# A change to a kernel

A Trainium2 kernel in Tile. Each change is traced through the code before it is run; then its result is given, and at the end why.

## The inputs

From the reference program:

~~~python
D_MODEL = 1024
BATCH = 1
SEQ = 512
DEPTH = 2
N_A = DEPTH // 2
N_B = DEPTH - N_A
HG_HEADS = 8
HG_EXPAND = 128
HG_FDIM = HG_HEADS * HG_EXPAND
HG_HEAD_V = D_MODEL // HG_HEADS
HG_CHUNK = 64
DA_HEADS = 8
DA_HEAD_DIM = D_MODEL // (2 * DA_HEADS)
DA_V_DIM = 2 * DA_HEAD_DIM
DA_QDIM = DA_HEADS * 2 * DA_HEAD_DIM
DA_VDIM_TOTAL = DA_HEADS * DA_V_DIM
Q_BLOCK = 128
REL_BUCKETS = 32
REL_MAX_DIST = 128
D_FF = 2816
CONV_W = 3
EPS = 1e-6
kernel_name = 'yoco_hgrn2_diffattn_convffn'
_drawn_inputs = setup_inputs
def setup_inputs(seed: int = 0) -> dict:
    key = jax.random.key(seed)
    ks = jax.random.split(key, 22)
    def nrm(k, shape, scale):
        return jax.random.normal(k, shape, jnp.float32) * scale
    def gain(k, shape):
        return 1.0 + nrm(k, shape, 0.02)
    D = D_MODEL
    return {
        'x': nrm(ks[0], (BATCH, SEQ, D), 1.0),
        'a_w_in': nrm(ks[1], (N_A, D, 3 * HG_FDIM + HG_HEADS * HG_HEAD_V), D ** -0.5),
        'a_w_out': nrm(ks[2], (N_A, HG_HEADS * HG_HEAD_V, D), (HG_HEADS * HG_HEAD_V) ** -0.5),
        'a_gnorm': gain(ks[3], (N_A, HG_HEADS * HG_HEAD_V)),
        'a_lb_logits': nrm(ks[4], (N_A + 1, HG_FDIM), 0.5),
        'b_w_q': nrm(ks[5], (N_B, D, DA_QDIM), D ** -0.5),
        'b_w_o': nrm(ks[6], (N_B, DA_VDIM_TOTAL, D), DA_VDIM_TOTAL ** -0.5),
        'b_lam_q1': nrm(ks[7], (N_B, DA_HEAD_DIM), 0.1),
        'b_lam_k1': nrm(ks[8], (N_B, DA_HEAD_DIM), 0.1),
        'b_lam_q2': nrm(ks[9], (N_B, DA_HEAD_DIM), 0.1),
        'b_lam_k2': nrm(ks[10], (N_B, DA_HEAD_DIM), 0.1),
        'b_subln': gain(ks[11], (N_B, DA_V_DIM)),
        'kv_norm': gain(ks[12], (D,)),
        'kv_w': nrm(ks[13], (D, DA_QDIM + DA_VDIM_TOTAL), D ** -0.5),
        'rel_table': nrm(ks[14], (REL_BUCKETS, DA_HEADS), 0.5),
        'norm_mix': gain(ks[15], (DEPTH, D)),
        'norm_ffn': gain(ks[16], (DEPTH, D)),
        'ffn_w_up': nrm(ks[17], (DEPTH, D, 2 * D_FF), D ** -0.5),
        'ffn_conv_w': nrm(ks[18], (DEPTH, CONV_W, 2 * D_FF), CONV_W ** -0.5),
        'ffn_conv_b': nrm(ks[19], (DEPTH, 2 * D_FF), 0.02),
        'ffn_w_down': nrm(ks[20], (DEPTH, D_FF, D), D_FF ** -0.5),
        'final_norm': gain(ks[21], (D,)),
    }
def setup_inputs(seed=0):
    import zlib
    import numpy as np
    out = dict(_drawn_inputs(seed))
    spreads = {}
    factors = {'a_gnorm': 4.178,
     'b_lam_k1': 24.272,
     'b_lam_q2': 21.912,
     'b_lam_k2': 33.955,
     'b_subln': 24.53,
     'kv_norm': 4.083,
     'norm_ffn': 2.907,
     'final_norm': 7.537,
     'b_lam_q1': 8.0,
     'ffn_conv_b': 2.777}
    for name, (base, spread) in spreads.items():
        noise = np.random.default_rng([zlib.crc32(name.encode()), seed]).standard_normal(out[name].shape)
        drawn = base * np.exp(spread * noise) if base else spread * noise
        out[name] = __import__('jax').numpy.asarray(drawn.astype(out[name].dtype))
    for name, factor in factors.items():
        out[name] = (out[name] * factor).astype(out[name].dtype)
    return out
~~~

## The kernel

This version passes the check below. Parts that the changes do not touch are left out, as marked.

~~~python
import math
from collections import deque
from contextlib import ExitStack
import numpy as np
import concourse.bass as bass
import concourse.tile as tile
from concourse import mybir
from concourse._compat import with_exitstack
F32 = mybir.dt.float32
F32R = mybir.dt.float32r
I32 = mybir.dt.int32
AF = mybir.ActivationFunctionType
ALU = mybir.AluOpType
AX = mybir.AxisListType
PSUM = bass.MemoryType.PSUM
P = 128
T = 512
D = 1024
KD = D // P
NH = 8
DFF = 2816
KF = DFF // P
EPS = 1e-6
KB, QB = 6, 3
ORDERED = {mybir.EngineType.PE, mybir.EngineType.DVE, mybir.EngineType.Activation, mybir.EngineType.Pool}
U0, U1, U2, U3 = 8, 2, 3, 1
PIECES = {0: 1, 1: 3, 3: 6, 6: 8}
WARM = 8
FILL = 152
class Trunk:
    def __init__(self, tc, a, o):
        self.tc, self.nc, self.a, self.o = tc, tc.nc, a, o
    def enter(self, ctx):
        tc = self.tc
        self.cp = ctx.enter_context(tc.tile_pool(name="const", bufs=1))
        self.wp = ctx.enter_context(tc.tile_pool(name="weights", bufs=3))
        self.xp = ctx.enter_context(tc.tile_pool(name="xsplit", bufs=2 * KD))
        self.sp = ctx.enter_context(tc.tile_pool(name="small", bufs=2))
        self.dp = ctx.enter_context(tc.tile_pool(name="scratch", bufs=1, space=bass.MemoryType.DRAM))
    def const(self, shape, name, src=None, dt=F32):
        t = self.cp.tile(shape, dt, tag=name, name=name)
        if src is not None:
            self.nc.sync.dma_start(t, src)
        return t
    def split(self, x, hi, lo, gain=None):
        nc = self.nc
        if gain is None:
            i = nc.scalar.copy(hi, x)
            j = nc.vector.tensor_tensor(lo, x, hi.bitcast(F32), ALU.subtract)
        else:
            i = nc.scalar.activation(hi, x, AF.Identity, scale=gain)
            j = nc.vector.scalar_tensor_tensor(lo, x, gain, hi.bitcast(F32), ALU.mult, ALU.subtract)
        self.last = (i.ins, j.ins)
    def x_split(self, n, g, pool=None):
        pool = pool or self.xp
        g = None if g is None else self.gain(g, n)
        hi = pool.tile([P, T], F32R, tag="xs", name=f"xh{n}", bufs=2 * KD)
        lo = pool.tile([P, T], F32R, tag="xs", name=f"xl{n}", bufs=2 * KD)
        self.split(self.x[n], hi, lo, g)
        return hi, lo
    def stage(self, src, width=1024, gain=None, k0=0, cols=P):
        st = self.wp.tile([P, 1024], F32, tag="wst", name="wst", bufs=3)
        dst = st[:, :width]
        if len(src.shape) == 3:
            dst = dst.rearrange("p (n k) -> p n k", n=src.shape[1])
        self.nc.sync.dma_start(dst, src)
        if gain is not None:
            n = width // cols
            w = st[:, :width].rearrange("p (k c) -> p k c", k=n)
            g = self.gains[:, gain, k0:k0 + n].unsqueeze(2).broadcast_to([P, n, cols])
            self.nc.gpsimd.tensor_tensor(w, w, g, ALU.mult)
        return st
    def weight_tiles(self):
        return (self.wp.tile([P, 1024], F32R, tag="whi", name="whi"),
                self.wp.tile([P, 1024], F32R, tag="wlo", name="wlo"))
    def weight_split(self, st, width=1024):
        hi, lo = self.weight_tiles()
        self.split(st[:, :width], hi[:, :width], lo[:, :width])
        return hi, lo
    def weights(self, src, width=1024):
        return self.weight_split(self.stage(src, width), width)
    def mm3(self, out, s, m, start, stop):
        mm = self.nc.tensor.matmul
        mm(out, s[0], m[0], start=start, stop=False)
        mm(out, s[0], m[1], start=False, stop=False)
        mm(out, s[1], m[0], start=False, stop=stop)
    def banks(self, ctx, name, **tags):
        self.ps = ctx.enter_context(self.tc.tile_pool(name=f"ps_{name}", bufs=1, space=PSUM, reuse_waits="tile"))
        self.tags = tags
    def bank(self, tag="mm"):
        n, size = self.tags[tag]
        return self.ps.tile([P, size * T], F32, tag=tag, name=tag, bufs=n)
    def proj(self, ps, w, xs, ks, first=0, last=KD - 1):
        hi, lo = w[0], w[1]
        for k in ks:
            j = k - w[2] if len(w) > 2 else k
            c = slice(j * P, (j + 1) * P)
            self.mm3(ps, (hi[:, c], lo[:, c]), xs[k], k == first, k == last)
    def proj_first(self, items, xs, last, between=()):
        for n, (ps, w) in enumerate(items):
            self.proj(ps, w, xs, range(last))
            if n < len(between):
                between[n]()
        for ps, w in items:
            self.proj(ps, w, xs, [last])
    def norm_steps(self, acc, name, tag):
        got = []
        return (lambda: got.append(self.sums(acc, tag)),
                lambda: got.append(self.rstd(got[0], name, tag))), got
    def sq_add(self, acc, x, first, now=True):
        nc = self.nc
        if first:
            nc.scalar.activation(acc, x, AF.Square)
            return None
        sq = self.sp.tile([P, T], F32, tag="sq", name="sq", bufs=2)
        nc.scalar.activation(sq, x, AF.Square)
        add = lambda engine=nc.vector: engine.tensor_tensor(acc, acc, sq, ALU.add)
        return add() if now else add
    def rsqrt_steps(self, out, ms, n):
        v, sp = self.nc.vector, self.sp
        def tmp(dt=F32):
            return sp.tile([P, 4], dt, tag="rs", name="rs", bufs=18)[:, :n]
        i = tmp(I32)
        steps = [lambda: v.tensor_scalar(i, ms.bitcast(I32), -0.5, float(0x5F3759DF), ALU.mult, ALU.add)]
        def newton(r, rn):
            t, u = tmp(), tmp()
            return [lambda: v.scalar_tensor_tensor(t, r, -0.5, ms, ALU.mult, ALU.mult),
                    lambda: v.tensor_tensor(u, t, r, ALU.mult),
                    lambda: v.scalar_tensor_tensor(rn, u, 1.5, r, ALU.add, ALU.mult)]
# ... lines 130 to 135 left out
    def rsqrt(self, out, ms, n):
        for step in self.rsqrt_steps(out, ms, n):
            step()
    def sums(self, acc, tag, chunks=range(4)):
        ss = self.bank(tag)
        for c in chunks:
            self.nc.tensor.matmul(ss[:, c:c + 1], acc[:, c * P:(c + 1) * P], self.ones[:, 0:1], start=True, stop=True)
        return ss
    def by_column(self, out, col):
        self.nc.tensor.transpose(out, col.broadcast_to([P, P]), self.ident)
    def rms(self, ss, name, n=D):
        nc, sp = self.nc, self.sp
        ms = sp.tile([P, 4], F32, tag="rms", name=f"rms_{name}")
        nc.vector.tensor_scalar(ms, ss[:, 0:4], 1.0 / n, EPS, ALU.mult, ALU.add)
        rc = sp.tile([P, 4], F32, tag="rcol", name=f"rcol_{name}")
        self.rsqrt(rc, ms, 4)
        return rc
    def rows(self, rc, name, tag):
        rb_ps = self.bank(tag)
        for c in range(4):
            self.by_column(rb_ps[:, c * P:(c + 1) * P], rc[:, c:c + 1])
        rb = self.sp.tile([P, T], F32, tag="rbc", name=f"rbc_{name}")
        self.nc.scalar.copy(rb, rb_ps)
        return rb
    def rstd(self, ss, name, tag):
        rc = self.rms(ss, name)
        return self.rows(rc, name, tag), rc
    def setup(self):
        nc, a = self.nc, self.a
        self.gains = self.cp.tile([P, 7, KD], F32, tag="gains", name="gains")
        nc.scalar.dma_start(self.gains, a["gains"])
        nc.scalar.preload_act_table_set("sigmoid_and_others")
        self.x = [self.const([P, T], f"x{n}") for n in range(KD)]
        self.ones = self.const([P, P], "ones")
        nc.gpsimd.memset(self.ones, 1.0)
    def setup_rest(self):
        nc, a = self.nc, self.a
        pk = self.cp.tile([P, 497], F32, tag="pack", name="pack")
        nc.scalar.dma_start(pk, a["pack"])
        self.ident = pk[:, 0:128]
        self.lbl = pk[:, 128:144].rearrange("p (r h) -> p r h", r=2)
        self.cw = pk[:, 144:408].rearrange("p (l i n) -> p l i n", l=2, i=3)
        self.cb = pk[:, 408:496].rearrange("p (l n) -> p l n", l=2)
        self.subg = pk[:, 496:497]
        self.mask = self.cp.tile([P, 144], I32, tag="mask", name="mask")
        nc.scalar.dma_start(self.mask, a["c_mask"])
    def gain(self, which, n):
        return self.gains[:, which, n:n + 1]
    def begin(self, xs, acc, products, raw):
# ... lines 185 to 193 left out
        sqs = [acc] + [self.sp.tile([P, T], F32, tag="sq", name="sq", bufs=2) for _ in range(KD - 1)]
        tail = range(max(PIECES), KD)
        def add(n):
            v.tensor_tensor(acc, acc, sqs[n], ALU.add)
# ... lines 198 to 225 left out
    def hgrn(self, xs, acc, on_tile):
        tc, nc, a, sp = self.tc, self.nc, self.a, self.sp
        v, s = nc.vector, nc.scalar
        with ExitStack() as ctx:
            hp = ctx.enter_context(tc.tile_pool(name="hgrn", bufs=1))
            self.banks(ctx, "hgrn", mm=(4, 1), at=(4, 1))
            raw = hp.tile([P, 3, 2 * T], F32, tag="y0", name="raw")
            yt = [None] + [hp.tile([P, 2, T], F32R, tag=f"y{h}", name=f"y{h}") for h in range(3, NH)]
            f_ps, q_ps, g_ps = (self.bank() for _ in range(3))
            rb, rc, w_i = self.begin(xs, acc, (f_ps, q_ps, g_ps), raw)
            yt[0] = hp.tile([P, 3, 2, T], F32R, tag="y0", name="y0")
            ys = [(yt[0][:, h, 0], yt[0][:, h, 1]) for h in range(3)] + [(y[:, 0], y[:, 1]) for y in yt[1:]]
            dl = hp.tile([P, NH], F32, tag="dl", name="dl")
            v.tensor_tensor(dl, self.lbl[:, 0], self.lbl[:, 1], ALU.subtract)
            lb = hp.tile([P, NH], F32, tag="lb", name="lb")
            om = hp.tile([P, NH], F32, tag="om", name="om")
            s.activation(lb, dl, AF.Sigmoid)
            s.activation(om, dl, AF.Sigmoid, scale=-1.0)
            scd = [hp.tile([P, 4, P], F32, tag=f"scd{i}", name=f"scd{i}") for i in range(2)]
            sd = [hp.tile([P, 4, 32], F32, tag=f"sd{i}", name=f"sd{i}") for i in range(2)]
            for t in scd + sd:
                nc.gpsimd.memset(t, 0.0)
            oacc = hp.tile([P, T], F32, tag="oacc", name="oacc")
            def big(tag, name, bufs):
                return hp.tile([P, T], F32, tag=tag, name=name, bufs=bufs)
            def project(n):
                w = self.weights(a["w_fqg"][n])
                ps = self.bank("mm")
                self.proj(ps, w, xs, range(KD))
                return ps
            def values(qt):
                ws = w_i if qt == 0 else [self.weights(a["w_i"][qt, n]) for n in range(2)]
                vt = hp.tile([P, 4, 256], F32, tag="vt", name="vt", bufs=2)
                for j in range(4):
                    ps = self.bank("mm")
                    tk = slice(j * P, (j + 1) * P)
                    for k in range(KD):
                        hi, lo = ws[k // 4]
                        c = slice((k % 4) * 256, (k % 4) * 256 + 256)
                        self.mm3(ps[:, :256], (xs[k][0][:, tk], xs[k][1][:, tk]), (hi[:, c], lo[:, c]),
                                 k == 0, k == KD - 1)
                    s.activation(vt[:, j], ps[:, :256], AF.Identity, scale=rc[:, j:j + 1])
                return vt
            def prep(h, f_ps, q_ps):
# ... lines 270 to 275 left out
                F = big("F", "F", 1)
# ... lines 277 to 283 left out
                r1 = hp.tile([P, 10, P], F32, tag="r1", name="r1", bufs=2)
# ... lines 285 to 292 left out
                suf = hp.tile([P, 2, P], F32, tag="suf", name="suf")
                tot = hp.tile([P, P], F32, tag="tot", name="tot")
# ... lines 295 to 303 left out
                r2 = hp.tile([P, 7, 32, 4], F32, tag="r2", name="r2", bufs=1)
# ... lines 305 to 312 left out
                su2 = hp.tile([P, 2, 32], F32, tag="su2", name="su2")
                tot16 = hp.tile([P, 32], F32, tag="tot16", name="tot16")
# ... lines 315 to 329 left out
                while b < 128:
# ... lines 331 to 339 left out
                    tn = hp.tile([P, n], F32, tag=f"tot{2 * b}", name=f"tot{2 * b}")
# ... lines 341 to 344 left out
            def intra(h, vt, r1, r2, qs, ks, tt):
# ... lines 346 to 373 left out
                kt = hp.tile([P, 3 * P], F32, tag="kt", name="kt")
# ... lines 375 to 378 left out
                S = hp.tile([P, 3, P], F32, tag="S", name="S")
# ... lines 380 to 390 left out
                sd16 = sdt.rearrange("p c (n i o) -> p c i n o", i=4, o=4)
                def put(dst, m, src):
                    m = m.unsqueeze(1).broadcast_to([P, 4] + list(m.shape)[1:])
                    v.copy_predicated(dst, m, src)
# ... lines 395 to 418 left out
            def gate(h, g_ps):
                ge, sg = big("tmp", "ge", 4), big("tmp", "sg", 4)
                v.tensor_tensor(ge, g_ps, rb, ALU.mult)
                s.activation(sg, ge, AF.Sigmoid)
                gg = big("gg", "gg", 2)
                v.tensor_tensor(gg, ge, sg, ALU.mult)
                return gg
            def keep(h, po):
                o = big("o", "o", 2)
                self.sq_add(oacc, po, h == 0)
                s.copy(o, po)
                return o
            def readout(h, o, gg):
                y = big("tmp", "y", 4)
                v.scalar_tensor_tensor(y, o, self.gain(6, h), gg, ALU.mult, ALU.mult)
                self.split(y, *ys[h])
# ... lines 435 to 456 left out
    def residual(self, w_src, ys, kt, on_tile, rb=None, late=False, extra=(), between=(), final=None):
        v = self.nc.vector
        def finish(n, ps):
            if rb is not None:
                t = self.sp.tile([P, T], F32, tag="res", name="res", bufs=1)
                v.tensor_tensor(t, ps, rb(), ALU.mult)
                v.tensor_tensor(self.x[n], self.x[n], t, ALU.add)
            else:
                v.tensor_tensor(self.x[n], self.x[n], ps, ALU.add)
            on_tile(n)
# ... lines 467 to 484 left out
    def last_tile(self, w_src, ys, kt, acc, out):
        nc, v, sp = self.nc, self.nc.vector, self.sp
        ws = []
        for k0 in range(0, kt, 8):
# ... lines 489 to 492 left out
        ps = [self.bank() for _ in range(2)]
        sq = [sp.tile([P, T], F32, tag="sq", name="sq", bufs=2) for _ in range(2)]
        def product(half, ks):
            for k in ks:
                hi, lo = ws[k // 8]
                c = slice(k % 8 * P, k % 8 * P + P)
                self.mm3(ps[half][:, :256], (hi[:, c], lo[:, c]), (ys[k][0][:, t[half]], ys[k][1][:, t[half]]),
                         k == 0, k == kt - 1)
        def scaled(n, c):
            nc.scalar.activation(xg[n][:, c], x[n][:, c], AF.Identity, scale=self.gain(5, n))
        def squares(half):
            c = t[half]
            v.tensor_tensor(x[last][:, c], x[last][:, c], ps[half][:, :256], ALU.add)
            nc.scalar.activation(sq[half][:, c], x[last][:, c], AF.Square)
            scaled(last, c)
        def tmp(dt=F32):
            return sp.tile([P, 4], dt, tag="rs", name="rs", bufs=18)[:, :2]
        def sums(src, half):
            return self.sums(src, "mm", (2 * half, 2 * half + 1))[:, 2 * half:2 * half + 2]
        def factor(half):
# ... lines 513 to 528 left out
        def spread(r):
            both = [self.bank() for _ in range(2)]
            for rb in both:
                for c in range(2):
                    self.by_column(rb[:, c * P:(c + 1) * P], r[:, c:c + 1])
            return both
        def finish(half, rb):
            by_pool = (KD - 2, KD - 1) if half else (KD - 3, KD - 2, KD - 1)
            rs = sp.tile([P, T], F32, tag="rbc", name="rbc_fin")
            nc.scalar.copy(rs[:, :256], rb[1][:, :256])
            y = [self.xp.tile([P, 2, 256], F32, tag="xs", name="fin", bufs=2 * KD) for _ in range(KD // 2)]
            for n in by_pool:
                nc.gpsimd.tensor_tensor(y[n // 2][:, n % 2], xg[n][:, t[half]], rs[:, :256], ALU.mult)
            for n in range(by_pool[0]):
                v.tensor_tensor(y[n // 2][:, n % 2], xg[n][:, t[half]], rb[0][:, :256], ALU.mult)
            queues = (nc.sync, nc.scalar if half else nc.sync)
            for n in range(0, KD, 2):
                queues[n // 2 % 2].dma_start(out[n:n + 2, :, t[half]].rearrange("n p t -> p n t"), y[n // 2])
        with self.tc.manual_schedule(engines=ORDERED):
            xg = [self.xp.tile([P, T], F32, tag="xs", name="xg", bufs=2 * KD) for _ in range(KD)]
# ... lines 549 to 563 left out
    def ffn(self, layer, xs, acc, on_tile, final=None):
        tc, nc, a = self.tc, self.nc, self.a
        v, s = nc.vector, nc.scalar
        with ExitStack() as ctx:
            fp = ctx.enter_context(tc.tile_pool(name=f"ffn{layer}", bufs=1, reuse_waits="tile"))
            self.banks(ctx, f"ffn{layer}", mm=(8, 1))
            hid = [(fp.tile([P, T], F32R, tag=f"hh{j}", name=f"hh{j}"),
                    fp.tile([P, T], F32R, tag=f"hl{j}", name=f"hl{j}")) for j in range(KF)]
            us = [fp.tile([P, T + 2], F32, tag=f"u{i}", name=f"u{i}") for i in range(3)]
            for u in us:
                nc.gpsimd.memset(u[:, 0:2], 0.0)
            count = 0
            def conv(ps, n):
                nonlocal count
                u = us[count % 3]
                count += 1
                w = lambda i: self.cw[:, layer, i, n:n + 1]
                v.tensor_tensor(u[:, 2:], ps, rb, ALU.mult)
                c = fp.tile([P, T], F32, tag="c", name="c", bufs=3)
                s.activation(c, u[:, 2:], AF.Identity, bias=self.cb[:, layer, n:n + 1], scale=w(2))
                v.scalar_tensor_tensor(c, u[:, 1:T + 1], w(1), c, ALU.mult, ALU.add)
                v.scalar_tensor_tensor(c, u[:, 0:T], w(0), c, ALU.mult, ALU.add)
                return c
            def pair(j, pg, pv):
                cg = conv(pg, j)
                s.activation(cg, cg, AF.Silu)
                cv = conv(pv, KF + j)
                v.tensor_tensor(cv, cv, cg, ALU.mult)
                self.split(cv, *hid[j])
            up = a["w_up"][layer]
            first = [(self.bank("mm"), self.weights(up[n])) for n in range(3)]
            steps, got = self.norm_steps(acc, f"f{layer}", "mm")
            self.proj_first(first, xs, KD - 1, (lambda: None,) + steps)
            rb = got[1][0]
            ps3 = self.bank("mm")
            self.proj(ps3, self.weights(up[3]), xs, range(KD))
            pair(0, first[0][0], first[1][0])
            pair(1, first[2][0], ps3)
            for j in range(2, KF):
                pp = []
                for n in (2 * j, 2 * j + 1):
                    ps = self.bank("mm")
                    self.proj(ps, self.weights(up[n]), xs, range(KD))
                    pp.append(ps)
                pair(j, *pp)
            self.residual(a["w_down"][layer], hid, KF, on_tile, final=final)
    def bias_vector(self):
        nc, a = self.nc, self.a
        tab = self.sp.tile([P, T], F32, tag="sq", name="btab", bufs=2)
        nc.scalar.dma_start(tab[0:32, 0:NH + 384], a["rel"])
        u = self.sp.tile([P, T], F32, tag="sq", name="bvec", bufs=2)
        nc.scalar.dma_start(u[0:NH, 0:384], a["c_far"])
        ps = self.bank("at")
        nc.tensor.matmul(ps[:NH, :384], tab[0:32, 0:NH], tab[0:32, NH:NH + 384], start=True, stop=True)
        nc.vector.tensor_tensor(u[0:NH, 0:384], u[0:NH, 0:384], ps[:NH, :384], ALU.subtract)
        once = self.dp.tile([NH, 383], F32, tag="bonce", name="bonce")
        nc.sync.dma_start(once, u[0:NH, 0:383])
        self.bdram = self.dp.tile([NH, P, 383], F32, tag="bdram", name="bdram")
        nc.sync.dma_start(self.bdram, once.unsqueeze(1).broadcast_to([NH, P, 383]))
    def attention(self, xkv, acc, on_tile):
# ... lines 624 to 626 left out
        with ExitStack() as ctx:
            ap = ctx.enter_context(tc.tile_pool(name="attn", bufs=2, reuse_waits="tile"))
            self.banks(ctx, "attn", mm=(2, 1), sc=(4, 1), tp=(1, 1), po=(1, 1))
            def minus_lambda():
                lm = self.sp.tile([64, 4 + FILL], F32, tag="lm", name="lm", bufs=1)[:, :4]
                nc.sync.dma_start(lm, a["lam"])
                pr = self.sp.tile([64, 2], F32, tag="lmp", name="lmp", bufs=1)
# ... lines 634 to 636 left out
                e = self.sp.tile([P, 2], F32, tag="lme", name="lme", bufs=1)
                s.activation(e, pl[:, 0:2], AF.Exp)
                d = self.sp.tile([P, 1], F32, tag="lmd", name="lmd", bufs=1)
                v.tensor_tensor(d, e[:, 1:2], e[:, 0:1], ALU.subtract)
                lam = self.sp.tile([P, 1], F32, tag="lam", name="lam", bufs=1)
                v.tensor_scalar(lam, d, -LAMBDA_INIT, None, ALU.add)
                return lam
            nbs = {}
            def bias(h0):
                nb = nbs[h0 // 2] = ap.tile([P, 2, T], F32, tag="nb", name="nb")
                nc.gpsimd.memset(nb[:, :, 0:256], 0.0)
                rows = self.bdram[h0:h0 + 2]
                nc.sync.dma_start(nb[:, :, 256:T], bass.AP(rows.tensor, rows.offset + P - 1,
                                                           [[382, P], [P * 383, 2], [1, 256]]))
            class Load:
                def __init__(me, src, gain=None, k0=0, cols=P):
                    me.src, me.gain, me.k0, me.cols = src, gain, k0, cols
                def stage(me):
                    me.st = self.stage(me.src, 1024, me.gain, me.k0, me.cols)
                def high(me):
                    me.w = self.weight_tiles()
                    s.copy(me.w[0], me.st)
                def low(me):
                    v.tensor_tensor(me.w[1], me.st, me.w[0].bitcast(F32), ALU.subtract)
            half = KD // 2
            def out_load(m, k0):
                return Load(a["w_o"][2 * m:2 * m + 2, :, k0 * P:(k0 + half) * P].rearrange("n p k -> p n k"))
            K = [[Load(a["w_kq"][2 * h], 2)] for h in range(NH)]
            Q = [[Load(a["w_kq"][2 * h + 1], 3)] for h in range(NH)]
            V = [[Load(a["w_v"][p, hf], 2, 4 * hf, 256) for hf in range(2)] for p in range(NH // 2)]
            O = [[out_load(m, k0) for m in range(KD // 2)] for k0 in (0, half)]
            order = [*K[0], *Q[0], *K[1], *V[0], *Q[1]]
            for p in range(1, NH // 2):
                order += [*K[2 * p], *Q[2 * p], *K[2 * p + 1], *Q[2 * p + 1], *V[p]]
            order += O[0] + O[1]
            staged, ready, lows, live, todo = deque(), deque(), deque(), [], deque(order)
            def stage_next(most=3):
                while todo and len(staged) < most:
                    staged.append(todo.popleft())
                    staged[-1].stage()
            def high_next():
                if staged and len(live) + len(ready) < 3:
                    ready.append(staged.popleft())
                    ready[-1].high()
                    lows.append(ready[-1].low)
            def low_next():
                while lows:
                    lows.popleft()()
            def split_next():
                high_next()
                low_next()
            def take(load):
                low_next()
                assert ready and ready[0] is load
                live.append(ready.popleft())
                return load.w
# ... lines 693 to 696 left out
            ys = [(ap.tile([P, T], F32R, tag=f"yh{h}", name=f"yh{h}", bufs=1),
                   ap.tile([P, T], F32R, tag=f"yl{h}", name=f"yl{h}", bufs=1)) for h in range(NH)]
            lam = minus_lambda()
            bias(0)
            side, chain = deque(), deque()
            def some(most=1):
                for queue, most in ((side, most), (chain, 3)):
                    for _ in range(min(most, len(queue))):
                        queue.popleft()()
            lower, upper = slice(0, 64), slice(64, 128)
            parts = ((lower, upper), (upper, lower))
            kls = [ap.tile([P, 2, T], F32R, tag=f"kl{i}", name=f"kl{i}", bufs=1) for i in range(2)]
            for t in kls:
                for c, (own, other) in enumerate(parts):
                    nc.gpsimd.memset(t[other, c].bitcast(F32), 0.0)
            qs, ks, vs = {}, {}, {}
            def evac(ps, scale=1.0):
                t = ap.tile([P, T], F32, tag="kq", name="kq")
                v.scalar_tensor_tensor(t, ps, scale, rb, ALU.mult, ALU.mult)
                return t
            def queries(h, ps):
                q = evac(ps, -0.125)
                t = qs[h] = ap.tile([P, 2, T], F32R, tag="qs", name="qs")
                for c, (own, other) in enumerate(parts):
                    side.append(lambda c=c, own=own: s.copy(t[own, c], q[own]))
                for c, (own, other) in enumerate(parts):
                    side.append(lambda c=c, own=own, other=other:
                                v.tensor_tensor(t[other, c], q[own], t[own, c].bitcast(F32), ALU.subtract))
            def keys(h, ps):
                k = evac(ps)
                hi = ap.tile([P, 2, T], F32R, tag="kh", name="kh")
                lo = kls[h % 2]
                ks[h] = hi, lo
                def high(c, own, other):
                    s.copy(hi[own, c], k[own])
                    nc.gpsimd.tensor_copy(hi[other, c], k[own])
                for c, (own, other) in enumerate(parts):
                    side.append(lambda c=c, own=own, other=other: high(c, own, other))
                for c, (own, other) in enumerate(parts):
                    side.append(lambda c=c, own=own:
                                v.tensor_tensor(lo[own, c], k[own], hi[own, c].bitcast(F32), ALU.subtract))
            def product(load, done):
                ps, (hi, lo) = self.bank(), take(load)
                for k in range(KD):
                    c = slice(k * P, (k + 1) * P)
                    self.mm3(ps, (hi[:, c], lo[:, c]), xkv[k], k == 0, k == KD - 1)
                    if k == KD - 1:
                        live.remove(load)
                        done(ps)
                    yield k
            def values(p, js):
                if js[0] == 0:
                    for load in V[p]:
                        take(load)
                    vs[p] = ap.tile([P, 4, 256], F32, tag="vt", name="vt")
                for j in js:
                    ps = self.bank()
                    tk = slice(j * P, (j + 1) * P)
                    for k in range(KD):
                        hi, lo = V[p][k // 4].w
                        c = slice((k % 4) * 256, (k % 4) * 256 + 256)
                        self.mm3(ps[:, :256], (xkv[k][0][:, tk], xkv[k][1][:, tk]), (hi[:, c], lo[:, c]),
                                 k == 0, k == KD - 1)
                        if k == KD - 1:
                            s.activation(vs[p][:, j], ps[:, :256], AF.Identity, scale=rc[:, j:j + 1])
                            if j == 3:
                                for load in V[p]:
                                    live.remove(load)
                        if k % 2:
                            yield 4 * (j % 2) + k // 2
            def add(n, ps):
                v.tensor_tensor(self.x[n], self.x[n], ps, ALU.add)
            def out_product(m):
                w = take(O[0][m])
                for n in (2 * m, 2 * m + 1):
                    ps = self.bank()
                    for k in range(half):
                        self.proj(ps, w + (-(n % 2) * half,), ys, [k], 0, half - 1)
                        if k == half - 1:
                            add(n, ps)
                            if n % 2:
                                live.remove(O[0][m])
                        yield n % 2 * half + k
            late = []
            def late_product(m):
                w = take(O[1][m])
                for n in (2 * m, 2 * m + 1):
                    late.append((self.bank("mm" if m else "sc"), w + (half - n % 2 * half,)))
                    for k in range(half, KD - 1):
                        self.proj(*late[n], ys, [k], half, KD - 1)
                        yield n % 2 * half + k - half
            def pair(p):
                yield from product(K[2 * p][0], lambda ps: keys(2 * p, ps))
                yield from product(Q[2 * p][0], lambda ps: queries(2 * p, ps))
                yield from product(K[2 * p + 1][0], lambda ps: keys(2 * p + 1, ps))
                yield from product(Q[2 * p + 1][0], lambda ps: queries(2 * p + 1, ps))
                yield from values(p, range(4))
            def products():
                yield from product(K[1][0], lambda ps: keys(1, ps))
                yield from values(0, (0, 1))
                yield from product(Q[1][0], lambda ps: queries(1, ps))
                yield from values(0, (2, 3))
                for p in range(1, NH // 2):
                    yield from pair(p)
                for m in range(KD // 2):
                    yield from out_product(m)
                for m in range(2):
                    yield from late_product(m)
            work = products()
            def units(n, most=1):
                for _ in range(n):
                    k = next(work, None)
                    if k is None:
                        return
                    if k in (1, 2):
                        stage_next()
                    some(most)
            blocks, heads = {}, {}
            def scores(b):
                h, i = divmod(b, 4)
                if i == 0:
                    heads[h] = [self.sp.tile([P, 2, 4], F32, tag="sums", name="sums"),
                                self.sp.tile([P, 4], F32, tag="r0", name="r0"),
                                self.sp.tile([P, 4], F32, tag="oms", name="oms")]
                n = (i + 1) * P
                oi = slice(i * P, n)
                sc = [self.bank("sc")[:, :n] for c in range(2)]
                st = self.sp.tile([P, 2], F32, tag="stat", name="stat", bufs=4)
                pt = ap.tile([P, 2, T], F32, tag="p", name="p")
                for c in range(2):
                    mm(sc[c], qs[h][:, c, oi], ks[h][0][:, c, 0:n], start=True, stop=False)
                    mm(sc[c], qs[h][:, c, oi], ks[h][1][:, c, 0:n], start=False, stop=True)
                for c in range(2):
                    v.tensor_tensor_reduce(sc[c], sc[c], nbs[h // 2][:, h % 2, T - n:], 1.0, 3e38, ALU.add, ALU.min,
                                           st[:, c:c + 1])
                blocks[b] = pt
                def powers():
                    for c in range(2):
                        s.activation(pt[:, c, :n], sc[c], AF.Exp, bias=st[:, c:c + 1], scale=-1.0,
                                     accum_out=heads[h][0][:, c, i:i + 1])
                return powers
            def weigh(b):
                h, i = divmod(b, 4)
                n = (i + 1) * P
                sums, r0 = heads[h][:2]
                pt = blocks.pop(b)
                r1 = self.sp.tile([P, 2], F32, tag="r1", name="r1", bufs=4)
                v.reciprocal(r1[:, 0:1], sums[:, 1, i:i + 1])
                v.reciprocal(r0[:, i:i + 1], sums[:, 0, i:i + 1])
                v.scalar_tensor_tensor(r1[:, 1:2], sums[:, 0, i:i + 1], r1[:, 0:1], lam, ALU.mult, ALU.mult)
                at = blocks[b] = ap.tile([P, T], F32, tag="at", name="at")
                v.scalar_tensor_tensor(at[:, :n], pt[:, 1, :n], r1[:, 1:2], pt[:, 0, :n], ALU.mult, ALU.add)
            def turn(b):
                n = (b % 4 + 1) * P
                at = blocks.pop(b)
                tp = self.bank("tp")
                for j in range(b % 4 + 1):
                    nc.tensor.transpose(tp[:, j * P:(j + 1) * P], at[:, j * P:(j + 1) * P], self.ident)
                aT = blocks[b] = ap.tile([P, T], F32, tag="aT", name="aT")
                s.copy(aT[:, :n], tp[:, :n])
            def gather(b):
# ... lines 858 to 864 left out
                for j in range(i + 1):
                    mm(po[:, oi], aT[:, j * P:(j + 1) * P], vs[h // 2][:, j, (h % 2) * P:(h % 2 + 1) * P],
                       start=(j == 0), stop=(j == i))
                sq = self.sp.tile([P, T], F32, tag="sq", name="sq", bufs=2)
                s.activation(sq[:, :P], po[:, oi], AF.Square, scale=r0[:, i:i + 1], accum_out=ms[:, i:i + 1])
            def close(h):
                sums, r0, ms, po = heads.pop(h)
                o = ap.tile([P, T], F32, tag="o", name="o")
                me = self.sp.tile([P, 4], F32, tag="ome", name="ome")
                r = self.sp.tile([P, 4], F32, tag="or", name="or")
                by_token = o.rearrange("p (i x) -> p i x", i=4)
                def turn_back():
                    tp = self.bank("tp")
                    for i in range(4):
                        oi = slice(i * P, (i + 1) * P)
                        nc.tensor.transpose(tp[:, oi], o[:, oi], self.ident)
                    hi, lo = ys[h]
                    s.activation(hi, tp, AF.Identity, scale=self.subg2)
                    v.scalar_tensor_tensor(lo, tp, self.subg2, hi.bitcast(F32), ALU.mult, ALU.subtract)
                s.copy(o, po)
                chain.append(lambda: v.tensor_scalar(me, ms, 1.0 / P, EPS, ALU.mult, ALU.add))
                chain.extend(self.rsqrt_steps(r, me, 4))
                chain.append(lambda: v.tensor_tensor(r, r, r0, ALU.mult))
                chain.append(lambda: v.tensor_tensor(by_token, by_token, r.unsqueeze(2).broadcast_to([P, 4, P]),
                                                     ALU.mult))
                return turn_back
            with tc.manual_schedule(engines=ORDERED):
                first = [(self.bank("sc"), take(w[0])) for w in (K[0], Q[0])]
                steps, got = self.norm_steps(acc, "n1", "sc")
                self.proj_first(first, xkv, KD - 1, steps)
                live.clear()
                rb, rc = got[1]
                keys(0, first[0][0])
                queries(0, first[1][0])
                some(8)
# ... lines 900 to 904 left out
                for b in range(-2, 4 * NH):
                    h, i = divmod(b + 2, 4)
                    if h < NH:
                        if i == 0 and h % 2 == 1 and h < NH - 1:
                            bias(h + 1)
                        powers = scores(b + 2)
                    else:
                        powers = lambda: None
                    units(U1, 0)
                    if 0 <= b + 1 < 4 * NH:
                        weigh(b + 1)
                    if b < 0:
# ... lines 917 to 957 left out
LAMBDA_INIT = 0.8 - 0.6 * math.exp(-0.3 * 1)
def build(tc, a, o, stop=None):
    nc = tc.nc
    with ExitStack() as ctx:
# ... lines 962 to 964 left out
        def stage(g):
            acc = t.sp.tile([P, T], F32, tag="acc", name="acc")
            xs = []
            due = []
            def on_tile(n):
                for add in due:
                    add(nc.gpsimd)
                due.clear()
                if g is not None:
                    xs.append(t.x_split(n, None if g == "plain" else g))
                add = t.sq_add(acc, t.x[n], n == 0, False)
                if n == KD - 1 or g is None:
                    add and add()
                elif add:
                    due.append(add)
            return xs, acc, on_tile
        xs, acc, _ = stage(0)
        def dump():
            for n in range(KD):
                nc.sync.dma_start(o["out_t"][n], t.x[n])
        nxt = stage(1)
        t.hgrn(xs, acc, nxt[2])
        t.subg2 = t.const([P, 1], "subg2")
        nc.vector.tensor_scalar(t.subg2, t.subg, 1.0 - LAMBDA_INIT, None, ALU.mult)
        if stop == "x1":
            return dump()
        xs, acc, nxt = nxt[0], nxt[1], stage("plain")
        t.ffn(0, xs, acc, nxt[2])
        if stop == "x2":
            return dump()
        xs, acc, nxt = nxt[0], nxt[1], stage(4)
        t.attention(xs, acc, nxt[2])
        if stop == "x3":
            return dump()
        xs, acc, nxt = nxt[0], nxt[1], stage(None)
        t.ffn(1, xs, acc, nxt[2], (nxt[1], o["out_t"]))
def columns(vec):
    return np.ascontiguousarray(vec.reshape(-1, P).T)
def by_tile(w):
    k, n = w.shape
    return np.ascontiguousarray(w.reshape(k // P, P, n // P, P).transpose(2, 1, 0, 3).reshape(n // P, P, k))
def by_quarter(w):
    return np.ascontiguousarray(w.reshape(2, 4, P, 4, 256).transpose(3, 0, 2, 1, 4).reshape(4, 2, P, 1024))
# ... lines 1008 to 1028 left out
        lo = next(n for n in range(16, 129) if math.floor(math.log(n / 16) / math.log(8) * 16 + 1e-9) >= b - 16)
# ... lines 1030 to 1037 left out
def pack(i):
    hot, far = t5_buckets()
    i = {k: np.asarray(v) for k, v in i.items()}
    w_in = i["a_w_in"][0]
    q, f, iv, g = (w_in[:, n * D:(n + 1) * D] for n in range(4))
    fqg = np.stack([by_tile(f), by_tile(q), by_tile(g)], 1).reshape(24, P, D)
    d = {
        "x_t": np.ascontiguousarray(i["x"][0].T).reshape(KD, P, T),
        "w_fqg": fqg,
        "w_i": by_quarter(iv),
        "w_ao": by_tile(i["a_w_out"][0]),
        "gains": np.stack([columns(t) for t in (i["norm_mix"][0], i["norm_ffn"][0], i["kv_norm"], i["norm_mix"][1],
                                                i["norm_ffn"][1], i["final_norm"], i["a_gnorm"][0])], 1),
        "pack": np.concatenate([
            np.eye(P, dtype=np.float32), columns(i["a_lb_logits"][0]), columns(i["a_lb_logits"][1]),
            i["ffn_conv_w"].reshape(2, 3, 2 * KF, P).transpose(3, 0, 1, 2).reshape(P, -1),
            i["ffn_conv_b"].reshape(2, 2 * KF, P).transpose(2, 0, 1).reshape(P, -1),
            i["b_subln"][0].reshape(P, 1)], 1),
        "rel": np.concatenate([i["rel_table"], hot], 1),
        "lam": np.stack([i[k][0] for k in ("b_lam_q1", "b_lam_k1", "b_lam_q2", "b_lam_k2")], 1),
        "w_up": np.stack([by_tile(w).reshape(2, KF, P, D).transpose(1, 0, 2, 3).reshape(2 * KF, P, D)
                          for w in i["ffn_w_up"]]),
        "w_down": np.stack([by_tile(w) for w in i["ffn_w_down"]]),
        "w_kq": np.stack([by_tile(i["kv_w"][:, :D]), by_tile(i["b_w_q"][0])], 1).reshape(16, P, D),
        "w_v": by_quarter(i["kv_w"][:, D:]),
        "w_o": by_tile(i["b_w_o"][0]),
        "c_far": far,
        "c_mask": score_mask(),
    }
    return d
def kernel(**inputs):
    import concourse.bacc as bacc
    from concourse.bass_utils import run_bass_kernel_spmd
    arrays = {f"in_{k}_dram": np.ascontiguousarray(v) for k, v in pack(inputs).items()}
    nc = bacc.Bacc("TRN2", target_bir_lowering=False, num_devices=1)
    a = {k[3:-5]: nc.dram_tensor(k, v.shape, mybir.dt.from_np(v.dtype), kind="ExternalInput").ap()
         for k, v in arrays.items()}
    out = nc.dram_tensor("out_0_dram", (KD, P, T), F32, kind="ExternalOutput").ap()
# ... lines 1076 to 1081 left out
~~~

## The check

Each version is built for the chip and then run in the instruction-level simulator with its race detector on. The run must end, and the outputs must be finite and agree with the reference within bounds. A version can fail by a data race, a semaphore race, a deadlock, NaN or inf, wrong values, a read of memory that it has not written, or a refusal by the build. The simulator fills memory that was never written with NaN and refuses most reads of bytes that still belong to an earlier tile. Tile gives a tile its slot at its first write; tiles of one tag take their slots in the order in which the code first writes them, while other ready work may be reordered; a deadlock over slots is found when the kernel is built.

## Change 1, to the kernel above

~~~diff
--- before.py
+++ after.py
@@ -58,17 +58,12 @@
         lo = pool.tile([P, T], F32R, tag="xs", name=f"xl{n}", bufs=2 * KD)
         self.split(self.x[n], hi, lo, g)
         return hi, lo
-    def stage(self, src, width=1024, gain=None, k0=0, cols=P):
+    def stage(self, src, width=1024):
         st = self.wp.tile([P, 1024], F32, tag="wst", name="wst", bufs=3)
         dst = st[:, :width]
         if len(src.shape) == 3:
             dst = dst.rearrange("p (n k) -> p n k", n=src.shape[1])
         self.nc.sync.dma_start(dst, src)
-        if gain is not None:
-            n = width // cols
-            w = st[:, :width].rearrange("p (k c) -> p k c", k=n)
-            g = self.gains[:, gain, k0:k0 + n].unsqueeze(2).broadcast_to([P, n, cols])
-            self.nc.gpsimd.tensor_tensor(w, w, g, ALU.mult)
         return st
     def weight_tiles(self):
         return (self.wp.tile([P, 1024], F32R, tag="whi", name="whi"),
@@ -642,17 +637,16 @@
                 v.tensor_scalar(lam, d, -LAMBDA_INIT, None, ALU.add)
                 return lam
             nbs = {}
-            def bias(h0):
-                nb = nbs[h0 // 2] = ap.tile([P, 2, T], F32, tag="nb", name="nb")
-                nc.gpsimd.memset(nb[:, :, 0:256], 0.0)
-                rows = self.bdram[h0:h0 + 2]
-                nc.sync.dma_start(nb[:, :, 256:T], bass.AP(rows.tensor, rows.offset + P - 1,
-                                                           [[382, P], [P * 383, 2], [1, 256]]))
+            def bias(h):
+                nb = nbs[h] = ap.tile([P, T], F32, tag="nb", name="nb")
+                nc.gpsimd.memset(nb[:, 0:256], 0.0)
+                row = self.bdram[h]
+                nc.sync.dma_start(nb[:, 256:T], bass.AP(row.tensor, row.offset + P - 1, [[382, P], [1, 256]]))
             class Load:
-                def __init__(me, src, gain=None, k0=0, cols=P):
-                    me.src, me.gain, me.k0, me.cols = src, gain, k0, cols
+                def __init__(me, src):
+                    me.src = src
                 def stage(me):
-                    me.st = self.stage(me.src, 1024, me.gain, me.k0, me.cols)
+                    me.st = self.stage(me.src)
                 def high(me):
                     me.w = self.weight_tiles()
                     s.copy(me.w[0], me.st)
@@ -661,11 +655,11 @@
             half = KD // 2
             def out_load(m, k0):
                 return Load(a["w_o"][2 * m:2 * m + 2, :, k0 * P:(k0 + half) * P].rearrange("n p k -> p n k"))
-            K = [[Load(a["w_kq"][2 * h], 2)] for h in range(NH)]
-            Q = [[Load(a["w_kq"][2 * h + 1], 3)] for h in range(NH)]
-            V = [[Load(a["w_v"][p, hf], 2, 4 * hf, 256) for hf in range(2)] for p in range(NH // 2)]
+            K = [[Load(a["w_kq"][2 * h])] for h in range(NH)]
+            Q = [[Load(a["w_kq"][2 * h + 1])] for h in range(NH)]
+            V = [[Load(a["w_v"][p, hf]) for hf in range(2)] for p in range(NH // 2)]
             O = [[out_load(m, k0) for m in range(KD // 2)] for k0 in (0, half)]
-            order = [*K[0], *Q[0], *K[1], *V[0], *Q[1]]
+            order = [*K[0], *K[1], *Q[0], *V[0], *Q[1]]
             for p in range(1, NH // 2):
                 order += [*K[2 * p], *Q[2 * p], *K[2 * p + 1], *Q[2 * p + 1], *V[p]]
             order += O[0] + O[1]
@@ -709,9 +703,9 @@
             for t in kls:
                 for c, (own, other) in enumerate(parts):
                     nc.gpsimd.memset(t[other, c].bitcast(F32), 0.0)
-            qs, ks, vs = {}, {}, {}
+            qs, ks, vs, xq = {}, {}, {}, []
             def evac(ps, scale=1.0):
-                t = ap.tile([P, T], F32, tag="kq", name="kq")
+                t = ap.tile([P, T], F32, tag="kq", name="kq", bufs=1)
                 v.scalar_tensor_tensor(t, ps, scale, rb, ALU.mult, ALU.mult)
                 return t
             def queries(h, ps):
@@ -729,17 +723,17 @@
                 ks[h] = hi, lo
                 def high(c, own, other):
                     s.copy(hi[own, c], k[own])
-                    nc.gpsimd.tensor_copy(hi[other, c], k[own])
+                    nc.sync.dma_start(hi[other, c].bitcast(F32), hi[own, c].bitcast(F32))
                 for c, (own, other) in enumerate(parts):
                     side.append(lambda c=c, own=own, other=other: high(c, own, other))
                 for c, (own, other) in enumerate(parts):
                     side.append(lambda c=c, own=own:
                                 v.tensor_tensor(lo[own, c], k[own], hi[own, c].bitcast(F32), ALU.subtract))
-            def product(load, done):
+            def product(load, done, xs):
                 ps, (hi, lo) = self.bank(), take(load)
                 for k in range(KD):
                     c = slice(k * P, (k + 1) * P)
-                    self.mm3(ps, (hi[:, c], lo[:, c]), xkv[k], k == 0, k == KD - 1)
+                    self.mm3(ps, (hi[:, c], lo[:, c]), xs[k], k == 0, k == KD - 1)
                     if k == KD - 1:
                         live.remove(load)
                         done(ps)
@@ -785,19 +779,20 @@
                     for k in range(half, KD - 1):
                         self.proj(*late[n], ys, [k], half, KD - 1)
                         yield n % 2 * half + k - half
-            def pair(p):
-                yield from product(K[2 * p][0], lambda ps: keys(2 * p, ps))
-                yield from product(Q[2 * p][0], lambda ps: queries(2 * p, ps))
-                yield from product(K[2 * p + 1][0], lambda ps: keys(2 * p + 1, ps))
-                yield from product(Q[2 * p + 1][0], lambda ps: queries(2 * p + 1, ps))
-                yield from values(p, range(4))
+            def key_product(h):
+                return product(K[h][0], lambda ps: keys(h, ps), xkv)
+            def query_product(h):
+                return product(Q[h][0], lambda ps: queries(h, ps), xq)
             def products():
-                yield from product(K[1][0], lambda ps: keys(1, ps))
+                yield from query_product(0)
                 yield from values(0, (0, 1))
-                yield from product(Q[1][0], lambda ps: queries(1, ps))
+                yield from query_product(1)
                 yield from values(0, (2, 3))
                 for p in range(1, NH // 2):
-                    yield from pair(p)
+                    for h in (2 * p, 2 * p + 1):
+                        yield from key_product(h)
+                        yield from query_product(h)
+                    yield from values(p, range(4))
                 for m in range(KD // 2):
                     yield from out_product(m)
                 for m in range(2):
@@ -827,7 +822,7 @@
                     mm(sc[c], qs[h][:, c, oi], ks[h][0][:, c, 0:n], start=True, stop=False)
                     mm(sc[c], qs[h][:, c, oi], ks[h][1][:, c, 0:n], start=False, stop=True)
                 for c in range(2):
-                    v.tensor_tensor_reduce(sc[c], sc[c], nbs[h // 2][:, h % 2, T - n:], 1.0, 3e38, ALU.add, ALU.min,
+                    v.tensor_tensor_reduce(sc[c], sc[c], nbs[h][:, T - n:], 1.0, 3e38, ALU.add, ALU.min,
                                            st[:, c:c + 1])
                 blocks[b] = pt
                 def powers():
@@ -869,7 +864,7 @@
                 s.activation(sq[:, :P], po[:, oi], AF.Square, scale=r0[:, i:i + 1], accum_out=ms[:, i:i + 1])
             def close(h):
                 sums, r0, ms, po = heads.pop(h)
-                o = ap.tile([P, T], F32, tag="o", name="o")
+                o = self.sp.tile([P, T], F32, tag="res", name="o", bufs=1)
                 me = self.sp.tile([P, 4], F32, tag="ome", name="ome")
                 r = self.sp.tile([P, 4], F32, tag="or", name="or")
                 by_token = o.rearrange("p (i x) -> p i x", i=4)
@@ -889,13 +884,17 @@
                                                      ALU.mult))
                 return turn_back
             with tc.manual_schedule(engines=ORDERED):
-                first = [(self.bank("sc"), take(w[0])) for w in (K[0], Q[0])]
+                first = [(self.bank("sc"), take(K[h][0])) for h in range(2)]
                 steps, got = self.norm_steps(acc, "n1", "sc")
                 self.proj_first(first, xkv, KD - 1, steps)
                 live.clear()
                 rb, rc = got[1]
+                for n in range(KD):
+                    hi, lo = (ap.tile([P, T], F32R, tag=f"xq{part}{n}", name=f"xq{part}{n}", bufs=1) for part in "hl")
+                    self.split(self.x[n], hi, lo, self.gain(3, n))
+                    xq.append((hi, lo))
                 keys(0, first[0][0])
-                queries(0, first[1][0])
+                keys(1, first[1][0])
                 some(8)
                 units(2)
                 split_next()
@@ -905,7 +904,7 @@
                 for b in range(-2, 4 * NH):
                     h, i = divmod(b + 2, 4)
                     if h < NH:
-                        if i == 0 and h % 2 == 1 and h < NH - 1:
+                        if i == 0 and h < NH - 1:
                             bias(h + 1)
                         powers = scores(b + 2)
                     else:
@@ -971,7 +970,7 @@
                     add(nc.gpsimd)
                 due.clear()
                 if g is not None:
-                    xs.append(t.x_split(n, None if g == "plain" else g))
+                    xs.append(t.x_split(n, g))
                 add = t.sq_add(acc, t.x[n], n == 0, False)
                 if n == KD - 1 or g is None:
                     add and add()
@@ -988,7 +987,7 @@
         nc.vector.tensor_scalar(t.subg2, t.subg, 1.0 - LAMBDA_INIT, None, ALU.mult)
         if stop == "x1":
             return dump()
-        xs, acc, nxt = nxt[0], nxt[1], stage("plain")
+        xs, acc, nxt = nxt[0], nxt[1], stage(2)
         t.ffn(0, xs, acc, nxt[2])
         if stop == "x2":
             return dump()
@@ -1069,7 +1068,7 @@
     import concourse.bacc as bacc
     from concourse.bass_utils import run_bass_kernel_spmd
     arrays = {f"in_{k}_dram": np.ascontiguousarray(v) for k, v in pack(inputs).items()}
-    nc = bacc.Bacc("TRN2", target_bir_lowering=False, num_devices=1)
+    nc = bacc.Bacc("TRN2", target_bir_lowering=False, num_devices=1, dynamic_dma_scratch_size=1024)
     a = {k[3:-5]: nc.dram_tensor(k, v.shape, mybir.dt.from_np(v.dtype), kind="ExternalInput").ap()
          for k, v in arrays.items()}
     out = nc.dram_tensor("out_0_dram", (KD, P, T), F32, kind="ExternalOutput").ap()
~~~

### Trace

1. The hunks, in the diff's order.
 - `stage` loses its gain multiply on GpSimd (tag "wst").
 - `bias(h)` fills one [P, T] tile per head, tag "nb", 2 bufs.
 - `Load` loses its gain fields, and `order` now starts K0, K1, Q0, V0, Q1.
 - A list `xq` is added. `evac` gives tag "kq" `bufs=1`.
 - `high` replaces the GpSimd copy by a DMA within tile `hi`.
 - `product` takes `xs`; `pair` becomes `key_product` and `query_product`.
 - `scores` reads `nbs[h]`. `close` puts `o` on tag "res", 1 buf, in the small pool.
 - The opening takes K0 and K1, builds sixteen xq tiles, and calls `keys(0)` and `keys(1)`.
 - The loop calls `bias(h + 1)` for each head. `x_split(n, g)` uses `stage(2)`.
 - The DMA scratch size becomes 1024.

2. Is the gain algebra kept? Previously x was split plain, and the weights took gain 2 for K and V and gain 3 for Q. Now `stage(2)` gives xkv = x·gain2, and `self.split(self.x[n], hi, lo, self.gain(3, n))` gives x·gain3. In `pack`, index 2 is `kv_norm` and index 3 is `norm_mix[1]`, so both match. `rb` comes from the squares of plain x in either version. The attention writes `self.x` first in `add` of `out_product`, long after xq is read. The values agree.

3. Does the weight order match the takes? The opening takes K0 and K1. `products` then takes Q0, V0 (two loads), Q1, then K2, Q2, K3, Q3, V1. `order` gives K0, K1, Q0, V0, V0, Q1, then the same sequence for each p. The assertion `ready[0] is load` needs that order, and it agrees. The lines that preload the first three (693 to 696) are left out; their count of splits is unchanged.

4. `bias` per head: bias(0) writes slot 0. At h = 0, i = 0, bias(1) writes slot 1 before `scores` of head 0. At h = 1, i = 0, bias(2) needs slot 0; the readers of nb0 are the `tensor_tensor_reduce` lines of head 0, already issued in blocks 0 to 3. At h = 6, bias(7) is the last. The DMA pattern `[[382, P], [1, 256]]` from offset P-1 is the old one without its head dimension: the largest index is 127 + 127·382 + 255 = 48896, below 128·383 = 49024. The memset covers 0:256 and the DMA covers 256:512, so no byte is left unwritten.

5. The DMA in `high`: `hi[own, c]` is written by `s.copy`, then copied to `hi[other, c]`, both sides viewed as F32. There is no cast, so a hardware queue may carry it; the Trainium skill ties a casting DMA to GpSimd. The read follows a tracked write in the same tile, and the matmul's read follows the tracked DMA. Each c has 64 partitions on each side. The old copy rounded k afresh; the new one carries the already rounded bits, which are the same number.

6. Space in attention, per partition, padded to 32 bytes.
 - const: 224 + 16384 + 512 + 2016 + 576 + 32 = 19744.
 - weights: 36864. xsplit: 32768.
 - small: acc, sq and rbc 12288, res 2048, and about 2048 of little tiles (rs 576, lm 640, the rest 832) give 16384.
 - attn: nb 4096, yh/yl 32768, kl 8192, kq 2048, qs 8192, kh 8192, vt 8192, p 8192, at 4096, aT 4096, xq 32768 give 120832.

 The total is 226592. 224 KiB less 1024 bytes is about 223 KiB, assuming the scratch argument sets the reserve directly. The margin is about 1,600 bytes, so the printed tiles fit on that reading, though tiles in left-out lines could alter it.

7. Tag "kq" with one buffer: can two of its tiles be wanted at once? The opening runs, in code order, `keys(0, first[0][0])`, `keys(1, first[1][0])`, `some(8)`. Trip by trip:
 - `keys(0)`: `evac` creates t0, and `v.scalar_tensor_tensor(t, ps, scale, rb, ...)` writes it. t0 takes the only kq slot at that write. Four lambdas go into `side`: two `high` (ACT reads of t0) and two lo subtractions (DVE reads of t0, `v.tensor_tensor(lo[own, c], k[own], ...)`). None is issued yet.
 - `keys(1)`: `evac` creates t1, and DVE's `scalar_tensor_tensor` is issued to write it. Four more lambdas are queued.
 - `some(8)` issues all eight: ACT and DMA for head 0, DVE lo for head 0, then head 1's.

8. Does anything let t1 have a slot? t1's first write needs t0 released, and t0's release depends on all its accessors, among them the two DVE subtractions of head 0. These stand after t1's write in DVE's program order. The region is `with tc.manual_schedule(engines=ORDERED)`, and `ORDERED` names `EngineType.DVE`, so DVE's code order is held. t1's write therefore heads DVE's queue and waits for a release that only later DVE instructions can give. The cycle is evac(1) → release of t0 → lo(0) on DVE → behind evac(1).

9. Could the earlier pairing have hidden this? Before the change, `keys(0)` and `queries(0)` also made two kq tiles before `some(8)`, but `kq` carried the pool's default `bufs=2`, so t1 took the second slot. The change removes exactly that slot. `first` still holds both PSUM banks, so PSUM adds no obstacle. Nothing between the two `keys` calls drains `side`: `keys` itself only appends.

10. Later kq uses: between `key_product(2)` and `query_product(2)` there are eight units, and those run with `some(1)` drain the four side items; `units(U1, 0)` drains none. The left-out lines 917 to 957 decide the mix, but the opening is reached first.

11. `o` on "res" with one buffer: `s.copy(o, po)` of head h + 1 needs head h's `turn_back` to have been issued. Those calls lie in left-out lines, so this stays undecided. `residual` uses "res" only when `rb` is given, and the calls printed in `ffn` do not give it.

12. Weighing: gains, order, bias tiles, the in-tile DMA and the space sum close on printed lines. The kq cycle holds on every schedule, because both ends sit on the ordered DVE queue, and it would be found while the kernel is built. The forecast is a deadlock over the single kq slot at `keys(1)`. The remaining doubt is the tight space total, which could make the build refuse first.

Verdict before the run: it deadlocks (chance of passing: 5 in 100).

### Result

The version deadlocked.

~~~text
DeadlockException: Deadlock detected!
Tile nb_6356 (needed by I-6358, InstDMACopy from kernel.py::644) is waiting for a slot of tag 'nb' (without tag= or offset=, a tile's tag is its name) of pool 'attn' (bufs=2); all of that tag's slots are held by nb_5927, nb_6113.
Tile wst_6088 (needed by I-6089, InstDMACopy from kernel.py::66) is waiting for a slot of tag 'wst' (without tag= or offset=, a tile's tag is its name) of pool 'weights' (bufs=3); all of that tag's slots are held by wst_5895, wst_5897, wst_6079.
Tile kq_6057 (needed by I-6058, InstTensorScalarPtr from kernel.py::709) is waiting for a slot of tag 'kq' (without tag= or offset=, a tile's tag is its name) of pool 'attn' (bufs=1); all of that tag's slots are held by kq_6054.
If the tiles on a line above must be live at the same time, raise bufs= for their tag or give some of them another tag.
  line 1075, in kernel: with tile.TileContext(nc, schedule_with_timeline_sim=True) as tc:
~~~

## Trying a fix

Steps 7 and 8 found this fault: `kq_6057`, needed by I-6058, waits for the one 'kq' slot held by `kq_6054`, whose readers stand in `side` behind it. The repair drains `side` in `evac`, which covers every caller; a second buffer exceeds step 6's margin. `scores(0)` likely needs a drain of `queries(0)` too.

~~~diff
--- before.py
+++ after.py
@@ -706,4 +706,6 @@
             qs, ks, vs, xq = {}, {}, {}, []
             def evac(ps, scale=1.0):
+                while side:
+                    side.popleft()()
                 t = ap.tile([P, T], F32, tag="kq", name="kq", bufs=1)
                 v.scalar_tensor_tensor(t, ps, scale, rb, ALU.mult, ALU.mult)
@@ -902,4 +904,6 @@
                 split_next()
                 units(U0 - 4)
+                while side:
+                    side.popleft()()
                 for b in range(-2, 4 * NH):
                     h, i = divmod(b + 2, 4)
~~~

Every reader of the earlier kq tile is now issued before the next evacuation, so no ordered DVE write waits for a later DVE read. The drain before the loop puts all four writes of `qs[0]` ahead of `scores(0)`. No memory is added. The remaining risks are the space total of step 6 and the single "res" slot, whose release rests on left-out lines; both look likely to hold. Chance of passing: 76 in 100.

The patched version passed the check.

The run confirms the patched version on the check; it was not run on a chip. The drain in `evac` cures the fault, at the price that side work queued at an evacuation is issued at once instead of spread over units. `some(8)` between the two `keys` calls would mend the opening. Whether the drain before the loop is needed rests on line 902 of the first kernel, which is not printed, and no run tested either hunk alone.

## Why change 1 failed

The deciding rule comes from the code and the settled behaviour of tiles: a tile takes its slot at its first write, and `ORDERED` under `manual_schedule` keeps DVE's code order, so a write cannot wait for a release that needs reads standing behind it. In the first kernel the pool's `bufs=2` protected the same lines.

The second drain rests on another rule: a read must follow its writes in the code. `queries` only appends the writes of `qs[0]`, and no run shows whether they would have come too late.

On a chip. The build stops while the instructions are being ordered, so no program exists and nothing reaches a chip.

The trace in hindsight. The forecast was right. Steps 7 and 8 decided it, and they hold. The totals recount to 226592 bytes, with about 1,600 spare.

The trace did not follow `queries(0)`, moved out of the opening `some(8)`, to `scores(0)`. The patched version drains it before the loop, but whether it had to is not shown, since one line between, line 902 of the first kernel, is printed nowhere.

The pass settles, for the check, the space doubt of steps 6 and 12 and the "res" doubt of step 11, since those tiles are unchanged there. Steps 3, 10 and 11 leaned on left-out lines, and said so.

To carry over. When a tag loses a buffer and the readers of its tiles are queued in deferred lambdas, look at the first write that must reuse a slot. Every reader of that slot's earlier tile that runs on the same ordered engine, or that waits for work behind that write, must be issued before it. When a producer moves from the opening into such a queue, check that it is drained before its first reader.
